# A change to a kernel

A Trainium2 kernel in raw Bass. Each change is traced through the code before it is run; then its result is given, and at the end why.

## The inputs

From the reference program:

~~~python
D_MODEL = 1024
BATCH = 1
SEQ = 512
DEPTH = 2
N_EVEN = (DEPTH + 1) // 2
N_ODD = DEPTH // 2
EPS = 1e-6
ROPE_THETA = 10000.0
NEG_INF = -1e30
TINY = 1e-30
FORCE_SCORE = 1e9
Q_BLOCK = 128
S5_WIDTH = D_MODEL // 2
S5_GROUP = 16
S5_GROUPS = S5_WIDTH // S5_GROUP
S5_STATE = 64
DT_MIN = 1e-3
DT_MAX = 1e-1
MLA_HEADS = 4
MLA_NOPE = 128
MLA_ROPE = 64
MLA_V = 128
MLA_WIDTH = MLA_HEADS * MLA_V
MLA_KV_RANK = D_MODEL // 4
MLA_Q_RANK = 3 * MLA_KV_RANK
EVEN_SPLITS = (S5_WIDTH, S5_WIDTH, MLA_Q_RANK, MLA_KV_RANK, MLA_ROPE, MLA_WIDTH)
EVEN_IN = sum(EVEN_SPLITS)
EVEN_MIX = S5_WIDTH + MLA_WIDTH
NSA_HEADS = 8
NSA_GROUPS = 2
NSA_REP = NSA_HEADS // NSA_GROUPS
NSA_DIM = 128
NSA_WIDTH = NSA_HEADS * NSA_DIM
NSA_KV = NSA_GROUPS * NSA_DIM
CMP_LEN = 32
CMP_STRIDE = 16
CMP_HIDDEN = 256
SEL_BLOCK = 64
SEL_TOP = 16
SEL_Q_CHUNK = 32
WINDOW = 512
ODD_SPLITS = (NSA_WIDTH, NSA_KV, NSA_KV, NSA_KV, NSA_KV, NSA_KV, NSA_KV, 3 * NSA_HEADS, NSA_WIDTH)
~~~

The reference program's inputs, by name, type and shape:

~~~text
x: float32 [1, 512, 1024]
c: float32 [1, 1024]
positions: int32 [1, 512]
pre_norm_g: float32 [2, 1024]
post_norm_g: float32 [2, 1024]
w_ada: float32 [2, 1024, 3072]
b_ada: float32 [2, 3072]
ev_w_in: float32 [1, 1024, 2624]
ev_lam_re: float32 [1, 32, 64]
ev_lam_im: float32 [1, 32, 64]
ev_log_dt: float32 [1, 32]
ev_b_re: float32 [1, 32, 64, 16]
ev_b_im: float32 [1, 32, 64, 16]
ev_c_re: float32 [1, 32, 16, 64]
ev_c_im: float32 [1, 32, 16, 64]
ev_d_skip: float32 [1, 32, 16]
ev_w_glu: float32 [1, 512, 512]
ev_b_glu: float32 [1, 512]
ev_q_norm_g: float32 [1, 768]
ev_kv_norm_g: float32 [1, 256]
ev_w_uq: float32 [1, 768, 768]
ev_w_ukv: float32 [1, 256, 1024]
ev_w_out: float32 [1, 1024, 1024]
od_w_in: float32 [1, 1024, 3608]
od_cmp_k_pe: float32 [1, 32, 128]
od_cmp_k_w1: float32 [1, 4096, 256]
od_cmp_k_w2: float32 [1, 256, 128]
od_cmp_v_pe: float32 [1, 32, 128]
od_cmp_v_w1: float32 [1, 4096, 256]
od_cmp_v_w2: float32 [1, 256, 128]
od_w_out: float32 [1, 1024, 1024]
~~~

## The kernel

This version passes the check below. Parts that the changes do not touch are left out, as marked.

~~~python
import concourse.bass as bass
from concourse import mybir
from contextlib import ExitStack
import math
import numpy as np
F32 = mybir.dt.float32
F32R = mybir.dt.float32r
I32 = mybir.dt.int32
ALU = mybir.AluOpType
ACT = mybir.ActivationFunctionType
AX = mybir.AxisListType
P = 128
S = 512
NT = S // P
D = 1024
KD = D // P
EPS = 1e-6
TINY = 1e-30
NEG = -1e30
W5 = 512
NG, NH, NP_ = 32, 16, 64
L = 8
NC = S // L
TAPS = L + 1
MH, NOPE, RO, MV = 4, 128, 64, 128
QR, KVR = 768, 256
EV_CQ, EV_KPE, EV_ZB = 2 * W5, 2 * W5 + QR + KVR, 2 * W5 + QR + KVR + RO
MSCALE = (NOPE + RO) ** -0.5
HN, GN, REP, DN = 8, 2, 4, 128
NW = HN * DN
OD_KC, OD_VC, OD_KS, OD_VS, OD_KW, OD_VW = (NW + i * GN * DN for i in range(6))
OD_GATE = NW + 6 * GN * DN
OD_Z = OD_GATE + 3 * HN
NSCALE = DN ** -0.5
CL, CS, CH = 32, 16, 256
NCMP = (S - CL) // CS + 1
SLOT = 2048
RING = 4
R0 = 4
C_GELU = math.sqrt(2.0 / math.pi)
PI_SAFE = 3.1415925
MAGIC = 12582912.0
TWO_PI = 2 * math.pi
PI_A = 6.28125
PI_B = float(np.float32(TWO_PI - 6.28125))
PI_C = TWO_PI - PI_A - PI_B
V_C, V_PRE, V_BADA, V_POST, V_QN, V_KVN, V_BGLU, V_DSK, V_N = 0, 8, 24, 72, 88, 94, 96, 100, 104
SEMS = """c_loaded half_ready col_done out_half w_loaded0 w_loaded1 w_loaded2 w_loaded3 vec_loaded const_loaded pos_loaded x_loaded lam_loaded
s5_loaded small_w_loaded ident_ready masks_ready pool_chain dve_chain act_chain colT_done col_ready sc_ready
mod_done mod_ready ssq_done msq_done rstd_ready xn_ready xT_done hT_act tab_abs tab_sin tab_cos
lam_exp lam_red lam_sin pw_ready stT_done st_act CT_done C_act BB_done B_ready GT_done GT_act
Kc_done Kc_act T_zero T_stored W1_ready G_ready
pj_done pj_act th_act z_pool u_stored u_back V_done z_dve zero_ready
Xs_ready Y_done Y_act YT_done y_skip y_sq y_arg y_tanh y_gelu glu_done glu_act ya_ready
cq_msq cq_rstd cq_scaled cqT_done cqT_act q_done q_act kv_done kv_act rope_done
s_done s_max s_exp s_scaled pt_done pt_act pt_dve o_dve out_done out_sq out_msq out_rstd out_gpg gpg_done gpg_ready
out_res kc_ready hid_done hid_tanh hid_sq hid_arg hid_ready cmp_done cmp_act cmp_rope cs_done cs_sub cs_exp cs_scaled
cpt_done cpt_act gate_act gate_ready stored v_act rope1 hT_dve pv_done mrow_act mcol_done macc_done kz_ready hidT_done hidT_act gT_done pad_ready rot_ready r8_ready wo_used w1_used w_hi w_lo mix_hi mix_lo h_hi h_lo gate_w""".split()
def build_trunk(nc, t):
    with ExitStack() as ctx:
        def sb(name, shape, dt=F32):
            return ctx.enter_context(nc.sbuf_tensor(name, shape, dt))
        sem = {n: ctx.enter_context(nc.semaphore(n)) for n in SEMS}
        bank = [ctx.enter_context(nc.psum_tensor(f"bank{i}", [P, 512], F32)) for i in range(8)]
        ident = sb("ident", [P, P])
        swap = sb("swap", [P, P])
        identb = sb("identb", [P, P], mybir.dt.bfloat16)
        cmaskb = sb("cmaskb", [P, P], mybir.dt.bfloat16)
        cmpmask = sb("cmpmask", [P, NT, NCMP])
        valid = sb("valid", [P, NT])
# ... lines 71 to 88 left out
        def sb_split(name, shape):
            full = sb(name, shape)
            return full, nc.alloc_sbuf_tensor_at(name + "_r", shape, F32R, offset=nc.sbuf_base - 4 * int(np.prod(shape[1:])))
# ... lines 92 to 107 left out
        ARENA = oMA + 512
        arena = sb("arena", [P, ARENA])
        arena0 = nc.sbuf_base - 4 * ARENA
        def at_r(name, off, *shape):
            return nc.alloc_sbuf_tensor_at(name, [P, *shape], F32R, offset=arena0 + 4 * off)
        def at(off, *shape):
            n = int(np.prod(shape))
            assert off + n <= ARENA, (off + n, ARENA)
            v = arena[:, off:off + n]
            if len(shape) == 2:
                v = v.rearrange("p (a b) -> p a b", a=shape[0])
            if len(shape) == 3:
                v = v.rearrange("p (a b c) -> p a b c", a=shape[0], b=shape[1])
            return v
        W1 = at(oW1, NG, TAPS * NH)
        GT = at(oGT, NG, P)
# ... lines 124 to 126 left out
        TP = at(oT, NG, P)
        NPW = 2 * TAPS + 2 * L + 2 * L + 3
# ... lines 129 to 131 left out
        BA, BB = at(oH + 1696, NG, NH), at(oH + 2208, NG, NH)
        Bb, iBb = at(oH + 2720, NG, NH), at(oH + 3232, NG, NH)
        C1, C2 = at(oH + 3744, NG, NH), at(oH + 4256, NG, NH)
        CN = Gc[0].rearrange("p a b -> p (a b)")[:, 0:512].rearrange("p (a b) -> p a b", a=4)
        U = at(oH, NG, NC)
# ... lines 137 to 164 left out
        vs, vw = at(8192, NT, GN * DN), at(9216, NT, GN * DN)
        R = [at(10240, CL, GN, NCMP), at(10240 + 1984, CL, GN, NCMP)]
# ... lines 167 to 169 left out
        NB = GN * NCMP
        hidT = [at(19424, 2, NB), at(19548, 2, NB)]
        kcT, kct = at(19920, GN, NCMP), at(19982, 2, NB)
        hid, hsq = [at(20592 + 256 * b, 2, P) for b in range(2)], [at(21104 + 256 * b, 2, P) for b in range(2)]
        vc = at(20106, GN, DN)
        gates = at(20362, NT, 3 * HN)
        cstat = at(20458, 4, 16)
        gT = at(21616, S)
        Pm1, PT1 = at(20592, 3, S), at(22128, 2, S)
        rt1, th1 = at(23152, 2, S), at(24176, 2, S)
        mix1 = at(25200, KD, S)
        xn1 = at(14336, NT, D)
        hlo1, hlo1r = mix1, at_r("hlo1_r", 25200, KD, S)
        mixr = [at_r("mix0_r", oGT, KD, S), hlo1r]
        w_high = [l0sr, at_r("w_high_r", 29296, SLOT)]
        sqj = at(oROT, 2, S)
        otmp1 = at(2048, 2, D)
        def cols(w, r0, nk, c0, c1):
            return w[r0:r0 + nk * P, c0:c1].rearrange("(k p) n -> p k n", p=P)
        ev_in, od_in = t["ev_w_in"][0], t["od_w_in"][0]
        loads = []
        def use(key, pieces, shape):
            loads.append((key, pieces, shape))
        def ada(l, j0, j1):
            for j in range(j0, j1):
                use(("ada", l, j), [(slice(0, 256), cols(t["w_ada"][l], 0, KD, 256 * j, 256 * j + 256))], (KD, 256))
        def colchunks(key, w, c0, n, r0=0, nk=KD, j0=0):
            for j in range(n // 256):
                use((key, j0 + j), [(slice(0, 256), cols(w, r0, nk, c0 + 256 * j, c0 + 256 * j + 256))], (nk, 256))
# ... lines 199 to 227 left out
            for j in range(4):
                use(("w1", b, j), [(slice(0, CH), cols(w1, 1024 * j, 8, 0, CH))], (8, CH))
        colchunks("z", od_in, OD_Z, 1024)
        colchunks("wout1", t["od_w_out"][0], 0, 1024)
        order = {key: n for n, (key, _, _) in enumerate(loads)}
        npieces = [len(p) for _, p, _ in loads]
        def loaded_count(n):
            return 16 * sum(npieces[m] for m in range(n % RING, n + 1, RING))
        def slot(key):
            n = order[key]
            nk, w = loads[n][2]
            return ring[:, n % RING, 0:nk * w].rearrange("p (k n) -> p k n", k=nk)
        SPLIT = [key for key, _, _ in loads if key[0] in ("wout0", "kc", "vc", "ks", "vs", "kw", "vw", "q", "z", "wout1")]
        sorder = {key: n for n, key in enumerate(SPLIT)}
        def hi(key):
            nk, w = loads[order[key]][2]
            return w_high[sorder[key] % 2][:, 0:nk * w].rearrange("p (k n) -> p k n", k=nk)
        def lo(key):
            nk, w = loads[order[key]][2]
            return ringr[:, order[key] % RING, 0:nk * w].rearrange("p (k n) -> p k n", k=nk)
        def split_high(act, a, key):
            n = sorder[key]
            w_ready(act, key)
            if n >= 2:
                name, count = last_use(SPLIT[n - 2])
                act.wait_ge(sem[name], count)
            a.copy(hi(key), slot(key)).then_inc(sem["w_hi"], 1)
        def split_low(dve, v, key):
            dve.wait_ge(sem["w_hi"], sorder[key] + 1)
            v.tensor_tensor(lo(key), slot(key), hi(key).bitcast(F32), ALU.subtract).then_inc(sem["w_lo"], 1)
        def next_split(n):
            if n == 0 or PJ1[n] == ("gate",) or PJ1[n][-1] % 2:
                return None
            key = weights1(PJ1[n])
            if PJ1[n - 1] != ("gate",) and weights1(PJ1[n - 1]) == key or key in (("q", 3), ("z", 0)):
                return None
            return SPLIT[sorder[key] + 1]
        def w_ready(eng, key):
            eng.wait_ge(sem[f"w_loaded{order[key] % RING}"], loaded_count(order[key]))
        scr_u = nc.dram_tensor("scr_u", (NG, NH, L, NC), F32, kind="Internal").ap()
        SB, TB, OB = [3, 4, 5], [6, 7], [1, 2]
        ssx, msx, rsx = st1[:, 0:4], st1[:, 4:8], st1[:, 8:12]
        ssq_c, msq_c, rst_c = st1[:, 12:28], st1[:, 28:36], st1[:, 36:44]
        sso, mso, rso = st1[:, 44:52], st1[:, 52:56], st1[:, 56:60]
        dtc = st1[0:32, 60:61]
        xin = t["x"][0].rearrange("(i p) d -> p i d", p=P)
        out = t["out"][0].rearrange("(i p) d -> i p d", p=P)
# ... lines 275 to 281 left out
        PJ1 = ([("cmp", kv, g) for kv in range(2) for g in range(GN)]
               + [x for br in range(2) for x in [("k", br, g) for g in range(GN)] + [("v", br, i) for i in range(NT)]]
               + [("q", f) for f in range(HN)] + [("gate",)] + [("z", f) for f in range(HN)])
        NJ0 = len(PJ0)
        QT = [("uqn", 0), ("uqn", 1), ("uqp", 0), ("uqn", 2), ("uqn", 3), ("uqp", 1)]
        def weights1(tile):
            kind = tile[0]
            if kind == "cmp":
                return (("kc", "vc")[tile[1]], 0)
            if kind == "k":
                return (("ks", "kw")[tile[1]], 0)
            if kind == "v":
                return (("vs", "vw")[tile[1]], 0)
            return (kind, tile[1] // 2)
# ... lines 296 to 317 left out
        def _(sp):
# ... lines 319 to 322 left out
            for n, (key, pieces, (nk, w)) in enumerate(loads):
# ... lines 324 to 326 left out
                for where, src in pieces:
                    sp.dma_start(slot(key)[:, :, where], src).then_inc(sem[f"w_loaded{n % RING}"], 16)
                if n == RING - 1:
                    sp.dma_start(xr[:], xin).then_inc(sem["x_loaded"], 16)
# ... lines 331 to 333 left out
            for i in range(NT):
                sp.wait_ge(sem["out_res"], 2 * (NT + i + 1))
                sp.dma_start(out[i], xr[:, i, :]).then_inc(sem["stored"], 16)
            sp.wait_ge(sem["stored"], 16 * NT)
        @block.gpsimd
        def _(pool):
            g = nc.gpsimd
            chain = [0]
            def link(ins):
                chain[0] += 1
                ins.then_inc(sem["pool_chain"], 1)
                pool.wait_ge(sem["pool_chain"], chain[0])
# ... lines 346 to 367 left out
            def rstd(l):
                for i in range(NT):
                    pool.wait_ge(sem["msq_done"], NT * l + i + 1)
                    g.tensor_tensor(rsx[:, i:i + 1], msx[:, i:i + 1], neghalf[:, 0:1], ALU.pow).then_inc(sem["rstd_ready"], 1)
            def residual(l):
                for i in range(NT):
                    pool.wait_ge(sem["out_msq"], NT * l + i + 1)
                    g.tensor_tensor(rso[:, i:i + 1], mso[:, i:i + 1], neghalf[:, 0:1], ALU.pow).then_inc(sem["out_rstd"], 1)
                    pool.wait_ge(sem["out_gpg"], 2 * (NT * l + i) + 1)
                    if l == 0 and i == 0:
                        pool.wait_ge(sem["x_loaded"], 32)
                    g.tensor_tensor(xr[:, i, 0:512], xr[:, i, 0:512], (otmp, otmp1)[l][:, i % 2, 0:512], ALU.add).then_inc(sem["out_res"], 1)
# ... lines 380 to 388 left out
            def silu2(z, tanh, n, first, f0=0):
                for f in range(f0, f0 + n):
                    pool.wait_ge(sem["th_act"], first + f - f0 + 1)
                    link(g.tensor_scalar(tanh[:, f % 2, :], tanh[:, f % 2, :], 1.0, None, ALU.add))
                    g.tensor_tensor(z[:, f, :], z[:, f, :], tanh[:, f % 2, :], ALU.mult).then_inc(sem["z_pool"], 1)
# ... lines 394 to 398 left out
            g.memset(vc, 0.0).then_inc(sem["pad_ready"], 1)
            pool.wait_ge(sem["hid_done"], 2)
            g.memset(PcT.rearrange("p h n -> p (h n)"), 0.0).then_inc(sem["pad_ready"], 1)
# ... lines 402 to 404 left out
        def _(act):
            a = nc.scalar
            chain = [0]
            def link(ins):
                chain[0] += 1
                ins.then_inc(sem["act_chain"], 1)
                act.wait_ge(sem["act_chain"], chain[0])
            X = lambda n: small[0:32, NPW + n, :]
# ... lines 413 to 445 left out
            def squares(l):
                for i in range(NT):
                    if l == 0 and i == 0:
                        act.wait_ge(sem["x_loaded"], 16)
                    if l == 1:
                        act.wait_ge(sem["out_res"], 2 * (i + 1))
                        act.wait_ge(sem["out_sq"], 2 * NT)
                        if i:
                            act.wait_ge(sem["ssq_done"], NT + i)
                    a.activation((hT[:, 2 * i:2 * i + 2, :] if l == 0 else sqj).rearrange("p k n -> p (k n)"), xr[:, i, :], ACT.Square, accum_out=ssx[:, i:i + 1]).then_inc(sem["ssq_done"], 1)
            def sines(n, sin_out, cos_out, sgn, r_ap, abs_ap):
                act.wait_ge(sem["tab_abs"], n + 1)
                a.activation(sin_out, r_ap, ACT.Sin, scale=sgn).then_inc(sem["tab_sin"], 1)
                a.activation(cos_out, abs_ap, ACT.Sin, scale=-1.0, bias=halfpi[:]).then_inc(sem["tab_cos"], 1)
            squares(0)
            def mod_rows(d0, d1):
                for d in range(d0, d1):
                    act.wait_ge(sem["mod_done"], 2 * d + 2)
                    if d >= 2:
                        act.wait_ge(sem["mcol_done"], d - 1)
                    a.copy(mrow[0:1, d % 2, :], bank[7 * (d % 2)][0:1, :]).then_inc(sem["mrow_act"], 1)
# ... lines 467 to 489 left out
            def hT_tiles(l):
                act.wait_ge(sem["mod_ready"], 3 + 3 * l)
                for k in range(0, KD, 2):
                    act.wait_ge(sem["xT_done"], KD * l + k + 1)
                    a.activation((hT, hlo1)[l][:, k, :], bank[k % 4][:, :], ACT.Identity, bias=mod[:, l, k:k + 1],
                                 scale=pre[:, l, k:k + 1]).then_inc(sem["hT_act"], 1)
                    if l == 1:
                        act.wait_ge(sem["hT_act"], 4 + k // 2 + 1)
                        a.copy(hTr[:, k, :], hlo1[:, k, :]).then_inc(sem["h_hi"], 1)
                        act.wait_ge(sem["hT_dve"], 4 + k // 2 + 1)
                        a.copy(hTr[:, k + 1, :], hlo1[:, k + 1, :]).then_inc(sem["h_hi"], 1)
            hT_tiles(0)
            def pj_wait(n):
                act.wait_ge(sem["pj_done"], n + 1)
            def z_tile(n, b, z, tanh, f, zn):
                pj_wait(n)
                if zn >= 2:
                    act.wait_ge(sem["z_pool"], zn - 1)
                link(a.copy(z[:, f, :], b[:, :]))
                a.activation(tanh[:, zn % 2, :], b[:, :], ACT.Tanh, scale=0.5).then_inc(sem["th_act"], 1)
            thj = th[:, 0, 0:256]
            def G_transposed(b0):
                for b in range(b0, b0 + 4):
                    act.wait_ge(sem["GT_done"], b + 1)
                    a.copy(GT[:, 4 * b:4 * b + 4, :].rearrange("p g n -> p (g n)"), bank[4 + b % 4][:, :]).then_inc(sem["GT_act"], 1)
# ... lines 515 to 528 left out
            for n, tile in enumerate(PJ0):
# ... lines 530 to 551 left out
                elif tile[0] == "kpe":
                    pj_wait(n)
                    a.copy(kpT, bank[n % 4][:, :]).then_inc(sem["pj_act"], 1)
                    act.wait_ge(sem["u_stored"], 64)
                    act.wait_ge(sem["r8_ready"], 1)
                    for s in range(L):
                        act.dma_start(U[NH * s:NH * s + NH, :, :], scr_u[:, :, s, :].rearrange("g h c -> h g c")).then_inc(sem["u_back"], 16)
# ... lines 559 to 577 left out
            for n in range(6):
                if n % 3 < 2:
                    act.wait_ge(sem["q_done"], n + 1)
                    a.copy(qnT[:, 2 * (n // 3) + n % 3, :], bank[n % 4][:, :]).then_inc(sem["q_act"], 1)
            for n in range(8):
                act.wait_ge(sem["kv_done"], n + 1)
                dst = knT[:, n, :] if n < 4 else vM[:, n - 4, :]
                a.copy(dst, bank[4 + n % 4][:, :]).then_inc(sem["kv_act"], 1)
            for f in range(4):
                act.wait_ge(sem["glu_done"], f + 1)
                a.activation(y2[:, f, :], bank[f][:, :], ACT.Tanh, scale=0.25, bias=hbg[:, f:f + 1]).then_inc(sem["glu_act"], 1)
            def mix_high(l, f, mix):
                if l == 0 and f < 4:
                    act.wait_ge(sem["ya_ready"], f + 1)
                else:
                    act.wait_ge(sem["o_dve"], f - 3 if l == 0 else MH + f + 1)
                a.copy(hTr[:, f, :], mix[:, f, :]).then_inc(sem["mix_hi"], 1)
            def attend(l, units, n0, Pb, PTb, nP, mix):
                N, per = len(units), len(units) // (MH, HN)[l]
                for n in range(N + 6):
# ... lines 598 to 610 left out
                    if 0 <= m < N and m % 2 == 0:
                        w = P * (units[m][1] + 1)
                        act.wait_ge(sem["pt_done"], n0 + m + 1)
                        if m >= 2:
                            act.wait_ge(sem["pv_done"], n0 + m - 1)
                        a.copy(PTb[:, m % 2, 0:w], bank[TB[m % 2]][:, 0:w]).then_inc(sem["pt_act"], 1)
            act.wait_ge(sem["rope_done"], 3)
            split_high(act, a, SPLIT[0])
# ... lines 619 to 621 left out
            def y_squares(l):
                for e in range(2):
                    for i in range(NT):
                        if e == 0:
                            act.wait_ge(sem["out_half"], l + 1)
                        else:
                            act.wait_ge(sem["out_done"], NT * l + i + 1)
                        n = NT * e + i
                        if n:
                            act.wait_ge(sem["out_sq"], 2 * NT * l + n)
                        a.activation(sqj[:, 0, :], bank[2 * i + e][:, :], ACT.Square, accum_out=sso[:, n:n + 1]).then_inc(sem["out_sq"], 1)
            y_squares(0)
            squares(1)
            for j in range(2):
                act.wait_ge(sem["gpg_done"], 3 + j)
                a.copy(gpg[:, 512 * j:512 * j + 512], bank[6 + j][:, :]).then_inc(sem["gpg_ready"], 1)
            act.wait_ge(sem["xn_ready"], 2 * NT)
            act.dma_start(th1[:, 0, :].bitcast(I32), t["positions"].to_broadcast([P, S])).then_inc(sem["pos_loaded"], 16)
            split_high(act, a, SPLIT[5])
            a.copy(wgate_hi[:], wgate[:]).then_inc(sem["gate_w"], 1)
            hT_tiles(1)
            sines(1, tabN[:, 1, :], tabN[:, 0, :], cst[:, 2:3], rt1[:, 0, :], rt1[:, 1, :])
            n0 = NJ0
            def hidden():
                for b in range(2):
                    src = bank[4 + b][0:NB, 0:CH].rearrange("p (e n) -> p e n", e=2)
                    if b == 1:
                        split_high(act, a, ("z", 0))
                        split_high(act, a, ("z", 1))
                    act.wait_ge(sem["hid_done"], b + 1)
                    a.copy(hid[b][0:NB], src).then_inc(sem["hid_sq"], 1)
                    a.activation(hsq[b][0:NB], src, ACT.Square).then_inc(sem["hid_sq"], 1)
                for b in range(2):
                    act.wait_ge(sem["hid_arg"], b + 1)
                    a.activation(hsq[b][0:NB], hsq[b][0:NB], ACT.Tanh, scale=C_GELU).then_inc(sem["hid_tanh"], 1)
            for n, tile in enumerate(PJ1):
                kind, b = tile[0], bank[n % 4]
                if next_split(n) and tile != ("z", 4):
                    split_high(act, a, next_split(n))
                if tile == ("z", 0):
                    hidden()
                if tile == ("z", 4):
                    for b2 in range(2):
                        act.wait_ge(sem["hidT_done"], b2 + 1)
                        a.copy(hidT[b2], bank[6 + b2][:, 0:P].rearrange("p (e n) -> p e n", e=2)[:, :, 0:NB]).then_inc(sem["hidT_act"], 1)
                    split_high(act, a, next_split(n))
                    act.wait_ge(sem["cmp_done"], 2)
                    act.wait_ge(sem["pad_ready"], 1)
                    a.mul(vc[0:NCMP].rearrange("p g n -> p (g n)"), bank[5][0:NCMP, 0:GN * DN], 0.5).then_inc(sem["cmp_act"], 1)
                if tile == ("z", 6):
                    for g in range(GN):
                        act.wait_ge(sem["cs_sub"], g + 1)
                        pc = Pc[g].rearrange("p a n -> p (a n)")
# ... lines 675 to 677 left out
                if kind == "v":
                    a.copy((vs, vw)[tile[1]][:, tile[2], :], b[:, 0:256]).then_inc(sem["v_act"], 1)
                elif kind == "gate":
                    a.activation(gT[0:3 * HN], b[0:3 * HN, :], ACT.Tanh, scale=0.5).then_inc(sem["gate_act"], 1)
                elif kind == "z":
                    z_tile(n0 + n, b, zT, th1, tile[1], 8 + tile[1])
            split_high(act, a, ("wout1", 1))
            act.wait_ge(sem["pad_ready"], 2)
            for h in range(HN):
                act.wait_ge(sem["cpt_done"], h + 1)
                a.copy(PcT[0:NCMP, h, :], bank[h % 2][0:NCMP, :]).then_inc(sem["cpt_act"], 1)
            attend(1, U1, N0, Pm1, PT1, 3, mix1)
            for j in range(2, 4):
# ... lines 691 to 693 left out
        def _(dve):
            v = nc.vector
            chain = [0]
            def link(ins):
                chain[0] += 1
                ins.then_inc(sem["dve_chain"], 1)
                dve.wait_ge(sem["dve_chain"], chain[0])
            X = lambda n: small[0:32, NPW + n, :]
# ... lines 702 to 708 left out
            def reduce_angle(k, r, ang, absr):
                link(v.tensor_scalar(k, ang, 1.0 / TWO_PI, MAGIC, ALU.mult, ALU.add))
                link(v.tensor_scalar(k, k, MAGIC, None, ALU.subtract))
                link(v.scalar_tensor_tensor(r, k, -PI_A, ang, ALU.mult, ALU.add))
                link(v.scalar_tensor_tensor(r, k, -PI_B, r, ALU.mult, ALU.add))
                link(v.scalar_tensor_tensor(r, k, -PI_C, r, ALU.mult, ALU.add))
                link(v.tensor_scalar(r, r, PI_SAFE, -PI_SAFE, ALU.min, ALU.max))
                return v.scalar_tensor_tensor(absr, r, -1.0, r, ALU.mult, ALU.max)
# ... lines 717 to 723 left out
            def mean_squares(l):
                for i in range(NT):
                    dve.wait_ge(sem["ssq_done"], NT * l + i + 1)
                    v.tensor_scalar(msx[:, i:i + 1], ssx[:, i:i + 1], 1.0 / D, EPS, ALU.mult, ALU.add).then_inc(sem["msq_done"], 1)
            def normalise(l, dst):
                for i in range(NT):
                    dve.wait_ge(sem["rstd_ready"], NT * l + i + 1)
                    v.tensor_scalar(dst[:, i, :], xr[:, i, :], rsx[:, i:i + 1], None, ALU.mult).then_inc(sem["xn_ready"], 1)
            tt = [at(oD + 2048 + 256 * q, 4, NP_) for q in range(4)]
            def cmul(o_re, o_im, a_re, a_im, b_re, b_im, n, last=False):
# ... lines 734 to 738 left out
                link(v.tensor_tensor(T3, a_im, b_re, ALU.mult))
                v.tensor_tensor(o_re, T0, T1, ALU.subtract).then_inc(sem["dve_chain"], 1)
                chain[0] += 1
                ins = v.tensor_tensor(o_im, T2, T3, ALU.add)
# ... lines 743 to 746 left out
            def sm(a0, n):
                return small[0:32, a0:a0 + n, :]
            def one(a0, n):
                return small[0:32, a0:a0 + 1, :].to_broadcast([32, n, NP_])
# ... lines 751 to 775 left out
            def square():
                cmul(sm(w_re, 1), sm(w_im, 1), sm(w_re, 1), sm(w_im, 1), sm(w_re, 1), sm(w_im, 1), 1)
# ... lines 778 to 797 left out
            def scales(l):
                v.scalar_tensor_tensor(pre[:, l, :], mod[:, l, KD:2 * KD], 1.0, col[:, V_PRE + KD * l:V_PRE + KD * l + KD], ALU.add, ALU.mult).then_inc(sem["mod_ready"], 1)
                v.tensor_tensor(gcol[:, l, :], mod[:, l, 2 * KD:], col[:, V_POST + KD * l:V_POST + KD * l + KD], ALU.mult).then_inc(sem["mod_ready"], 1)
            def modulation0():
                dve.wait_ge(sem["mcol_done"], 6)
                v.tensor_tensor(mod[:, 0, :], bank[1][:, 0:24], col[:, V_BADA:V_BADA + 24], ALU.add).then_inc(sem["mod_ready"], 1)
                dve.wait_ge(sem["mod_ready"], 1)
                scales(0)
# ... lines 806 to 818 left out
                    ins.then_inc(sem["macc_done"], 1)
            def modulation1():
                dve.wait_ge(sem["pj_act"], evac0[-1])
                v.tensor_tensor(mod[:, 1, :], m1raw[:], col[:, V_BADA + 24:V_BADA + 48], ALU.add).then_inc(sem["mod_ready"], 1)
                dve.wait_ge(sem["mod_ready"], 4)
                scales(1)
            modulation0()
            def hT_tiles(l):
                dve.wait_ge(sem["mod_ready"], 3 + 3 * l)
                for k in range(1, KD, 2):
                    dve.wait_ge(sem["xT_done"], KD * l + k + 1)
                    v.tensor_scalar((hT, hlo1)[l][:, k, :], bank[k % 4][:, :], pre[:, l, k:k + 1], mod[:, l, k:k + 1], ALU.mult, ALU.add).then_inc(sem["hT_dve"], 1)
                    if l == 1:
                        for k2 in (k - 1, k):
                            h_low(k2)
            def h_low(k):
                dve.wait_ge(sem["h_hi"], k + 1)
                v.tensor_tensor(hlo1r[:, k, :], hlo1[:, k, :], hTr[:, k, :].bitcast(F32), ALU.subtract).then_inc(sem["h_lo"], 1)
# ... lines 837 to 849 left out
            def powers(base, n, qq, rev):
                a_ = st[:, base:base + n, 8 * qq:8 * qq + 8]
                if rev:
                    a_ = a_[:, ::-1, :]
                return a_.rearrange("p t g -> p g t").unsqueeze(3).to_broadcast([P, 8, n, NH])
            def per_tap(m, n, qq):
                return m[:, 8 * qq:8 * qq + 8, :].unsqueeze(2).to_broadcast([P, 8, n, NH])
# ... lines 857 to 878 left out
                def co(base):
                    return st[:, base:base + L, gs].rearrange("p a g -> p g a").unsqueeze(3).to_broadcast([P, 16, L, L])
                def fi_(base):
                    return st[:, base:base + L, gs].rearrange("p b g -> p g b").unsqueeze(2).to_broadcast([P, 16, L, L])
# ... lines 883 to 891 left out
            v.tensor_scalar(rots[0:64], rots[0:64], -1.0, None, ALU.mult).then_inc(sem["rot_ready"], 1)
# ... lines 893 to 895 left out
            v.memset(r8b[:, :, 0:1], 0.0).then_inc(sem["r8_ready"], 1)
            dve.wait_ge(sem["r8_ready"], 1)
            dve.wait_ge(sem["rot_ready"], 1)
# ... lines 899 to 939 left out
            def rope(dst, x, cos, sin, q, tmp, scalar=1.0):
                A, B = tmp
                link(v.scalar_tensor_tensor(A, x, scalar, cos, ALU.mult, ALU.mult))
                for b0 in range(0, P, 2 * q):
                    lo, hi = slice(b0, b0 + q), slice(b0 + q, b0 + 2 * q)
                    link(v.scalar_tensor_tensor(B[lo], x[hi], scalar, sin[hi], ALU.mult, ALU.mult))
                    link(v.scalar_tensor_tensor(B[hi], x[lo], scalar, sin[lo], ALU.mult, ALU.mult))
                return v.tensor_tensor(dst, A, B, ALU.add)
# ... lines 948 to 951 left out
            v.tensor_copy(kz[64:128], kpT[64:128]).then_inc(sem["kz_ready"], 1)
            v.memset(kz[0:64], 0.0).then_inc(sem["kz_ready"], 1)
            dve.wait_ge(sem["kz_ready"], 1)
            v.memset(kpT[64:128], 0.0).then_inc(sem["kz_ready"], 1)
            for j in range(2):
                dve.wait_ge(sem["q_done"], 3 * j + 3)
# ... lines 958 to 966 left out
            def mix_low(l, f, mix):
                dve.wait_ge(sem["mix_hi"], 8 * l + f + 1)
                v.tensor_tensor(mixr[l][:, f, :], mix[:, f, :], hTr[:, f, :].bitcast(F32), ALU.subtract).then_inc(sem["mix_lo"], 1)
            def attend(l, units, n0, Pb, PTb, nP, heads, mix, z, gated):
                N, per = len(units), len(units) // heads
                f0 = (4, 0)[l]
                for n in range(N + 6):
# ... lines 974 to 993 left out
                    if 0 <= m < N and m % 2 == 1:
                        w = P * (units[m][1] + 1)
                        dve.wait_ge(sem["pt_done"], n0 + m + 1)
                        if m >= 2:
                            dve.wait_ge(sem["pv_done"], n0 + m - 1)
                        v.tensor_copy(PTb[:, m % 2, 0:w], bank[TB[m % 2]][:, 0:w]).then_inc(sem["pt_dve"], 1)
                    m = n - 4
                    if 0 <= m < N and (m + 1) % per == 0:
                        h = m // per
                        dve.wait_ge(sem["pv_done"], n0 + m + 1)
                        v.scalar_tensor_tensor(mix[:, f0 + h, :], bank[OB[h % 2]][:, :], 0.5, z[:, h, :], ALU.mult, ALU.mult).then_inc(sem["o_dve"], 1)
            dve.wait_ge(sem["z_pool"], 8)
# ... lines 1006 to 1029 left out
            hT_tiles(1)
            dve.wait_ge(sem["gate_w"], 1)
            v.tensor_tensor(wgater[:], wgate[:], wgate_hi[:].bitcast(F32), ALU.subtract).then_inc(sem["gate_w"], 1)
            dve.wait_ge(sem["pos_loaded"], 32)
            ang = th1[:, 0, :]
            link(v.tensor_copy(rt1[:, 1, :], ang.bitcast(I32)))
            link(v.tensor_scalar(ang, rt1[:, 1, :], cst[:, 0:1], None, ALU.mult))
            reduce_angle(rt1[:, 1, :], rt1[:, 0, :], ang, rt1[:, 1, :]).then_inc(sem["tab_abs"], 1)
            dve.wait_ge(sem["tab_cos"], 2)
            link(v.tensor_scalar(tabN[:, 2:4, :].rearrange("p a n -> p (a n)"), tabN[:, 0:2, :].rearrange("p a n -> p (a n)"), NSCALE, None, ALU.mult))
            n0 = len(PJ0)
            rt = (rt1[:, 0, :], rt1[:, 1, :])
            for n, tile in enumerate(PJ1):
                kind, b = tile[0], bank[n % 4]
                if kind != "z" and next_split(n):
                    split_low(dve, v, next_split(n))
                if kind in ("cmp", "k", "q"):
                    dve.wait_ge(sem["pj_done"], n0 + n + 1)
                if kind == "cmp":
                    kv, gg = tile[1:]
                    for e in range(2):
                        ins = v.tensor_tensor(R[kv][:, CS * e:CS * e + CS, gg, :],
                                              b[:, CS * e:CS * e + CS * NCMP].rearrange("p (n l) -> p l n", l=CS),
                                              peT[:, CL * kv + CS * e:CL * kv + CS * e + CS].unsqueeze(2).to_broadcast([P, CS, NCMP]), ALU.add)
                        ins.then_inc(sem["kc_ready"], 1)
                elif kind == "k":
                    rope((ksT, kwT)[tile[1]][:, tile[2], :], b[:, :], tabN[:, 2, :], tabN[:, 3, :], 64, rt).then_inc(sem["rope1"], 1)
                    dve.wait_ge(sem["rope1"], sum(x[0] in ("k", "q") for x in PJ1[:n + 1]))
                elif kind == "q":
                    rope(qT[:, tile[1], :], b[:, :], tabN[:, 0, :], tabN[:, 1, :], 64, rt).then_inc(sem["rope1"], 1)
                    dve.wait_ge(sem["rope1"], sum(x[0] in ("k", "q") for x in PJ1[:n + 1]))
            dve.wait_ge(sem["gT_done"], 1)
            v.tensor_scalar(gates.rearrange("p i n -> p (i n)"), bank[6][:, 0:NT * 3 * HN], 0.5, 0.5, ALU.mult, ALU.add).then_inc(sem["gate_ready"], 1)
            split_low(dve, v, ("z", 0))
            for b in range(2):
                dve.wait_ge(sem["hid_sq"], 2 * (b + 1))
                hv, qv = hid[b][0:NB], hsq[b][0:NB]
                link(v.tensor_scalar(qv, qv, 0.044715, 1.0, ALU.mult, ALU.add))
                v.tensor_tensor(qv, qv, hv, ALU.mult).then_inc(sem["hid_arg"], 1)
            for b in range(2):
                hv, qv = hid[b][0:NB], hsq[b][0:NB]
                dve.wait_ge(sem["hid_tanh"], b + 1)
                v.scalar_tensor_tensor(hv, qv, 1.0, hv, ALU.add, ALU.mult).then_inc(sem["hid_ready"], 1)
            split_low(dve, v, ("z", 1))
            split_low(dve, v, ("z", 2))
            dve.wait_ge(sem["cmp_done"], 1)
# ... lines 1076 to 1079 left out
            split_low(dve, v, ("wout1", 0))
            dve.wait_ge(sem["gate_ready"], 1)
            for b in range(GN):
                pc4 = Pc[b].rearrange("p (r i) n -> p r i n", r=REP)
# ... lines 1084 to 1106 left out
        def _(pe):
# ... lines 1108 to 1111 left out
            def mod_row(d):
                if d >= 2:
                    pe.wait_ge(sem["mrow_act"], d - 1)
                for j in (2 * d, 2 * d + 1):
                    key = ("ada", 0, j)
                    w_ready(pe, key)
                    for k in range(KD):
                        ins = m.matmul(bank[7 * (d % 2)][0:1, 256 * (j % 2):256 * (j % 2) + 256], sc[:, k:k + 1], slot(key)[:, k, :],
                                       start=k == 0, stop=k == KD - 1)
                    ins.then_inc(sem["mod_done"], 1)
            def mod_cols(d):
                pe.wait_ge(sem["mrow_act"], d + 1)
                for f in range(4):
                    ins = m.transpose(bank[1][:, 4 * d + f:4 * d + f + 1], mrow[0:1, d % 2, P * f:P * f + P], ident[0:1, 0:1])
                ins.then_inc(sem["mcol_done"], 1)
            pe.wait_ge(sem["sc_ready"], 2)
            mod_row(0)
# ... lines 1129 to 1153 left out
            def gate_rows(l):
                pe.wait_ge(sem["mod_ready"], 3 + 3 * l)
                if l == 0:
                    pe.wait_ge(sem["C_act"], 3)
                else:
                    pe.wait_ge(sem["out_gpg"], 2 * NT)
                for k in range(KD):
                    ins = m.matmul(bank[6 + k // 4][:, P * (k % 4):P * (k % 4) + P], gcol[:, l, k:k + 1].to_broadcast([P, P]), ident[:], start=True, stop=True)
                    if k % 4 == 3:
                        ins.then_inc(sem["gpg_done"], 1)
# ... lines 1164 to 1175 left out
                        pe.wait_ge(sem["hT_dve"], 4 * l + (k - 5) // 2 + 1)
# ... lines 1177 to 1181 left out
            def h_ready(l):
                pe.wait_ge(sem["hT_act"], 4 * (l + 1))
                pe.wait_ge(sem["hT_dve"], 4 * (l + 1))
# ... lines 1185 to 1187 left out
            def f_tile(b, w, c0, rhs=hT, nk=KD):
                for k in range(nk):
                    ins = m.matmul(b[:, :], w[:, k, c0:c0 + P], rhs[:, k, :], start=k == 0, stop=k == nk - 1)
                return ins
            def t_tile(b, w, i, n):
                for k in range(KD):
                    ins = m.matmul(b, hT[:, k, P * i:P * i + P], w[:, k, 0:n], start=k == 0, stop=k == KD - 1)
                return ins
            def s5_transposes(b0):
                for b in range(b0, b0 + 4):
                    if b % 2 == 0:
                        pe.wait_ge(sem["G_ready"], b // 2 + 1)
                    if b == 0:
                        pe.wait_ge(sem["st_act"], 8)
                        pe.wait_ge(sem["gpg_ready"], 2)
                    if b >= 4:
                        pe.wait_ge(sem["GT_act"], b - 3)
                    for g in range(4):
                        ins = m.transpose(bank[4 + b % 4][:, P * g:P * g + P], Gc[(b // 2) % 2][:, 4 * (b % 2) + g, :], ident[:])
                    ins.then_inc(sem["GT_done"], 1)
            def s5_kernels(b0):
                for b in range(b0, b0 + 4):
                    pe.wait_ge(sem["W1_ready"], b // 2 + 1)
                    pe.wait_ge(sem["GT_act"], min(8, b + 5))
                    if b >= 4:
                        pe.wait_ge(sem["Kc_act"], b - 3)
                    for g in range(4):
                        ins = m.matmul(bank[4 + b % 4][0:NH, P * g:P * g + P], Bb[:, 4 * b + g, :], W1[:, 4 * b + g, 0:L * NH], start=True, stop=True)
                    ins.then_inc(sem["Kc_done"], 1)
            def s5_states():
                pe.wait_ge(sem["u_back"], 16 * L)
                pe.wait_ge(sem["GT_act"], 8)
                pe.wait_ge(sem["Kc_act"], 8)
                for b in range(4):
                    for g in range(8):
                        ins = m.matmul(bank[4 + b][:, NC * g:NC * g + NC], GT[:, 8 * b + g, :], U[:, 8 * b + g, :], start=True, stop=True)
                    ins.then_inc(sem["V_done"], 1)
# ... lines 1225 to 1237 left out
            def s5_features():
                pe.wait_ge(sem["Y_act"], 8)
                for f in range(4):
                    for s in range(L):
                        ins = m.transpose(bank[4 + f][:, NC * s:NC * s + NC], Yc[:, s, P * f:P * f + P], ident[0:NC, 0:NC])
                    ins.then_inc(sem["YT_done"], 1)
            def pj_free(n):
                if n >= 4:
                    kinds = [x[0] for x in PJ0[:n - 3]]
                    nz = sum(x in ("za", "zb") for x in kinds)
                    last = PJ0[n - 4][0]
                    if last in ("za", "zb"):
                        pe.wait_ge(sem["th_act"], nz)
                    else:
                        pe.wait_ge(sem["pj_act"], evac0[n - 4])
# ... lines 1253 to 1264 left out
                    pe.wait_ge(sem["macc_done"], 2 * tile[1] + 2)
# ... lines 1266 to 1316 left out
            def attend(units, n0, scores, Pb, PTb, heads, h0, values, extra):
                N, per = len(units), len(units) // heads
                def evacuated(m_):
                    pe.wait_ge(sem[("pt_act", "pt_dve")[m_ % 2]], n0 // 2 + m_ // 2 + 1)
                for n in range(N + 3):
# ... lines 1322 to 1338 left out
                    if u >= 0:
# ... lines 1340 to 1349 left out
                        for j in range(i + 1):
                            ins = m.matmul(dst, values(h, b, j), PTb[:, u % 2, P * j:P * j + P], start=first and j == 0, stop=last_b and j == i)
                        ins.then_inc(sem["pv_done"], 1)
            def scores0(dst, h, i, b, w):
                m.matmul(dst[:, 0:w], qnT[:, h, P * i:P * i + P], knT[:, h, 0:w], start=True, stop=False)
                m.matmul(dst[:, 0:w], qpT[:, h // 2, P * i:P * i + P], (kpT, kz)[h % 2][:, 0:w], start=False, stop=False)
# ... lines 1356 to 1358 left out
            pe.wait_ge(sem["rope_done"], 3)
            pe.wait_ge(sem["kz_ready"], 3)
            pe.wait_ge(sem["glu_act"], 4)
            attend(U0, 0, scores0, Pm, PT, MH, 0, lambda h, b, j: vM[:, j, P * h:P * h + P], None)
            def three(dst, ah, al, bh, bl, start, stop):
                m.matmul(dst, ah, bh, start=start, stop=False)
                m.matmul(dst, ah, bl, start=False, stop=False)
                return m.matmul(dst, al, bh, start=False, stop=stop)
            def output(l):
                for j in range(4):
                    key = (f"wout{l}", j)
                    pe.wait_ge(sem["w_lo"], sorder[key] + 1)
                    for ks in ([range(KD - 1), range(KD - 1, KD)] if j == 0 else [range(KD)]):
                        if j == 0:
                            pe.wait_ge(sem["mix_lo"], 8 * l + ks[-1] + 1)
                        if j == 0 and ks[0] == 0:
                            pe.wait_ge(sem["o_dve"], (MH, MH + HN)[l])
# ... lines 1376 to 1384 left out
                    if j in (0, 2):
                        ins.then_inc(sem["wo_used"], 1)
            output(0)
            gate_rows(1)
            x_transposes(1, xn1)
            def pj1_free(n):
                if n < 4:
                    pe.wait_ge(sem[("hT_act", "hT_dve")[n % 2]], 4 + n // 2 + 3)
                    return
                done = PJ1[:n - 3]
                kind = PJ1[n - 4][0]
                count = sum(x[0] == kind for x in done)
                if kind == "cmp":
                    pe.wait_ge(sem["kc_ready"], 2 * count)
                elif kind in ("k", "q"):
                    pe.wait_ge(sem["rope1"], sum(x[0] in ("k", "q") for x in done))
                elif kind == "v":
                    pe.wait_ge(sem["v_act"], count)
                elif kind == "gate":
                    pe.wait_ge(sem["gate_act"], 1)
                else:
                    pe.wait_ge(sem["th_act"], 8 + count)
            def hidden():
                pe.wait_ge(sem["kc_ready"], 8)
                for b in range(2):
                    for j in range(4):
                        key = ("w1", b, j)
                        w_ready(pe, key)
                        for l in range(8):
                            ins = m.matmul(bank[4 + b][0:NB, 0:CH], R[b][:, 8 * j + l, :, :].rearrange("p g n -> p (g n)"),
                                           slot(key)[:, l, :], start=j + l == 0, stop=j == 3 and l == 7)
                        if j < 3:
                            ins.then_inc(sem["w1_used"], 1)
                    ins.then_inc(sem["hid_done"], 1)
            def compressed():
                pe.wait_ge(sem["small_w_loaded"], 80)
                for b in range(2):
                    pe.wait_ge(sem["hid_ready"], b + 1)
                    for e in range(2):
                        ins = m.transpose(bank[6 + b][:, 64 * e:64 * e + NB], hid[b][0:NB, e, :], ident[0:NB, 0:NB])
                    ins.then_inc(sem["hidT_done"], 1)
                pe.wait_ge(sem["hidT_act"], 2)
                for e in range(2):
                    ins = m.matmul(bank[4][:, 0:NB], w2[:, 0, e, :], hidT[0][:, e, :], start=e == 0, stop=e == 1)
# ... lines 1429 to 1434 left out
            def compressed_scores():
                pe.wait_ge(sem["cmp_rope"], 1)
                pe.wait_ge(sem["rope1"], 12)
                for g in range(GN):
                    for r in range(REP):
                        for i in range(NT):
                            c0 = NCMP * (NT * r + i)
                            ins = m.matmul(bank[6 + g][:, c0:c0 + NCMP], qT[:, REP * g + r, P * i:P * i + P], kcT[:, g, :], start=True, stop=True)
                    ins.then_inc(sem["cs_done"], 1)
            for n, tile in enumerate(PJ1):
                if tile == ("z", 0):
                    hidden()
                    pe.wait_ge(sem["gate_act"], 1)
                    for i in range(NT):
                        ins = m.transpose(bank[6][:, 24 * i:24 * i + 24], gT[0:24, P * i:P * i + P], ident[0:24, 0:24])
                    ins.then_inc(sem["gT_done"], 1)
                if tile == ("z", 4):
                    pe.wait_ge(sem["gate_ready"], 1)
                    compressed()
                if tile == ("z", 6):
# ... lines 1455 to 1457 left out
                if kind == "gate":
                    pe.wait_ge(sem["gate_w"], 2)
                else:
                    key = weights1(tile)
                    pe.wait_ge(sem["w_lo"], sorder[key] + 1)
                for k in range(KD):
                    if n == 0:
                        pe.wait_ge(sem["h_lo"], k + 1)
                    first, last = k == 0, k == KD - 1
                    if kind == "gate":
# ... lines 1468 to 1476 left out
            for h in range(HN):
                if h % REP == 0:
                    pe.wait_ge(sem["cs_scaled"], h // REP + 1)
                if h >= 2:
                    pe.wait_ge(sem["cpt_act"], h - 1)
                for i in range(NT):
                    ins = m.transpose(bank[h % 2][0:NCMP, P * i:P * i + P], Pc[h // REP][:, NT * (h % REP) + i, :], ident[:])
                ins.then_inc(sem["cpt_done"], 1)
            def scores1(dst, h, i, b, w):
                m.matmul(dst[:, 0:w], qT[:, h, P * i:P * i + P], (ksT, kwT)[b][:, h // REP, 0:w], start=True, stop=False)
            def extra(dst, h, i):
                m.matmul(dst, vc[:, h // REP, :], PcT[:, h, P * i:P * i + P], start=True, stop=False)
            pe.wait_ge(sem["v_act"], 8)
            pe.wait_ge(sem["cmp_act"], 1)
            pe.wait_ge(sem["cpt_act"], HN)
            attend(U1, N0, scores1, Pm1, PT1, HN, MH, lambda h, b, j: (vs, vw)[b][:, j, DN * (h // REP):DN * (h // REP) + DN], extra)
            output(1)
_INS = ['x', 'c', 'positions', 'pre_norm_g', 'post_norm_g', 'w_ada', 'b_ada', 'ev_w_in', 'ev_lam_re', 'ev_lam_im', 'ev_log_dt',
# ... lines 1495 to 1497 left out
def _constants():
    f = np.float32
    half_n, half_m = DN // 2, RO // 2
    inv = lambda half: (f(10000.0) ** (-np.arange(half, dtype=f) / f(half))).astype(f)
    p = np.arange(P)
    return np.stack([inv(half_n)[p % half_n], inv(half_m)[p % half_m], np.where(p < half_n, f(1), f(-1)),
                     np.where(p % RO < half_m, f(1), f(-1))], axis=1).astype(f)
def kernel(**inputs):
# ... lines 1506 to 1511 left out
    for name in _INS:
        a = _np.ascontiguousarray(inputs[name])
        arrays[f"in_{name}"] = a
        t[name] = nc.dram_tensor(f"in_{name}", a.shape, _mybir.dt.from_np(a.dtype), kind="ExternalInput").ap()
    arrays["in_cst"] = _constants()
    t["cst"] = nc.dram_tensor("in_cst", (P, 4), F32, kind="ExternalInput").ap()
    t["out"] = nc.dram_tensor("out_0", (1, S, D), F32, kind="ExternalOutput").ap()
# ... lines 1519 to 1522 left out
~~~

## The check

Each version is built for the chip and then run in the instruction-level simulator with its race detector on. The run must end, and the outputs must be finite and agree with the reference within bounds. A version can fail by a data race, a semaphore race, a deadlock, NaN or inf, wrong values, a read of memory that it has not written, or a refusal by the build. The simulator fills memory that was never written with NaN and refuses most reads of bytes that still belong to an earlier tile.

## Change 1, to the kernel above

~~~diff
--- before.py
+++ after.py
@@ -55,7 +55,7 @@
 cq_msq cq_rstd cq_scaled cqT_done cqT_act q_done q_act kv_done kv_act rope_done
 s_done s_max s_exp s_scaled pt_done pt_act pt_dve o_dve out_done out_sq out_msq out_rstd out_gpg gpg_done gpg_ready
 out_res kc_ready hid_done hid_tanh hid_sq hid_arg hid_ready cmp_done cmp_act cmp_rope cs_done cs_sub cs_exp cs_scaled
-cpt_done cpt_act gate_act gate_ready stored v_act rope1 hT_dve pv_done mrow_act mcol_done macc_done kz_ready hidT_done hidT_act gT_done pad_ready rot_ready r8_ready wo_used w1_used w_hi w_lo mix_hi mix_lo h_hi h_lo gate_w""".split()
+cpt_done cpt_act gate_act gate_ready stored v_act rope1 hT_dve pv_done mrow_act mcol_done macc_done kz_ready hidT_done hidT_act gT_done pad_ready rot_ready r8_ready wo_used w1_used w_hi w_lo R_hi R_lo mix_hi mix_lo h_hi h_lo gate_w""".split()
 def build_trunk(nc, t):
     with ExitStack() as ctx:
         def sb(name, shape, dt=F32):
@@ -182,6 +182,8 @@
         hlo1, hlo1r = mix1, at_r("hlo1_r", 25200, KD, S)
         mixr = [at_r("mix0_r", oGT, KD, S), hlo1r]
         w_high = [l0sr, at_r("w_high_r", 29296, SLOT)]
+        Rr = at_r("R_r", 10240, 2, CL * NB)
+        R_high = at_r("R_high", 14336, 2, CL * NB)
         sqj = at(oROT, 2, S)
         otmp1 = at(2048, 2, D)
         def cols(w, r0, nk, c0, c1):
@@ -237,7 +239,7 @@
             n = order[key]
             nk, w = loads[n][2]
             return ring[:, n % RING, 0:nk * w].rearrange("p (k n) -> p k n", k=nk)
-        SPLIT = [key for key, _, _ in loads if key[0] in ("wout0", "kc", "vc", "ks", "vs", "kw", "vw", "q", "z", "wout1")]
+        SPLIT = [key for key, _, _ in loads if key[0] in ("wout0", "kc", "vc", "ks", "vs", "kw", "vw", "q", "w1", "z", "wout1")]
         sorder = {key: n for n, key in enumerate(SPLIT)}
         def hi(key):
             nk, w = loads[order[key]][2]
@@ -259,7 +261,7 @@
             if n == 0 or PJ1[n] == ("gate",) or PJ1[n][-1] % 2:
                 return None
             key = weights1(PJ1[n])
-            if PJ1[n - 1] != ("gate",) and weights1(PJ1[n - 1]) == key or key in (("q", 3), ("z", 0)):
+            if PJ1[n - 1] != ("gate",) and weights1(PJ1[n - 1]) == key:
                 return None
             return SPLIT[sorder[key] + 1]
         def w_ready(eng, key):
@@ -645,9 +647,8 @@
             def hidden():
                 for b in range(2):
                     src = bank[4 + b][0:NB, 0:CH].rearrange("p (e n) -> p e n", e=2)
-                    if b == 1:
-                        split_high(act, a, ("z", 0))
-                        split_high(act, a, ("z", 1))
+                    for key in [("w1", b, j) for j in range(1, 4)] + [("w1", 1, 0) if b == 0 else ("z", 0)]:
+                        split_high(act, a, key)
                     act.wait_ge(sem["hid_done"], b + 1)
                     a.copy(hid[b][0:NB], src).then_inc(sem["hid_sq"], 1)
                     a.activation(hsq[b][0:NB], src, ACT.Square).then_inc(sem["hid_sq"], 1)
@@ -656,10 +657,14 @@
                     a.activation(hsq[b][0:NB], hsq[b][0:NB], ACT.Tanh, scale=C_GELU).then_inc(sem["hid_tanh"], 1)
             for n, tile in enumerate(PJ1):
                 kind, b = tile[0], bank[n % 4]
+                if tile == ("z", 0):
+                    hidden()
                 if next_split(n) and tile != ("z", 4):
                     split_high(act, a, next_split(n))
-                if tile == ("z", 0):
-                    hidden()
+                if tile == ("q", 0):
+                    for b2 in range(2):
+                        act.wait_ge(sem["kc_ready"], 4 * b2 + 4)
+                        a.copy(R_high[:, b2, :], R[b2].rearrange("p l g n -> p (l g n)")).then_inc(sem["R_hi"], 1)
                 if tile == ("z", 4):
                     for b2 in range(2):
                         act.wait_ge(sem["hidT_done"], b2 + 1)
@@ -1043,6 +1048,10 @@
                 kind, b = tile[0], bank[n % 4]
                 if kind != "z" and next_split(n):
                     split_low(dve, v, next_split(n))
+                if tile[0] == "q" and tile[1] in (1, 2):
+                    b2 = tile[1] - 1
+                    dve.wait_ge(sem["R_hi"], b2 + 1)
+                    v.tensor_tensor(Rr[:, b2, :], R[b2].rearrange("p l g n -> p (l g n)"), R_high[:, b2, :].bitcast(F32), ALU.subtract).then_inc(sem["R_lo"], 1)
                 if kind in ("cmp", "k", "q"):
                     dve.wait_ge(sem["pj_done"], n0 + n + 1)
                 if kind == "cmp":
@@ -1058,9 +1067,10 @@
                 elif kind == "q":
                     rope(qT[:, tile[1], :], b[:, :], tabN[:, 0, :], tabN[:, 1, :], 64, rt).then_inc(sem["rope1"], 1)
                     dve.wait_ge(sem["rope1"], sum(x[0] in ("k", "q") for x in PJ1[:n + 1]))
+            for key in SPLIT[sorder[("w1", 0, 1)]:sorder[("z", 0)] + 1]:
+                split_low(dve, v, key)
             dve.wait_ge(sem["gT_done"], 1)
             v.tensor_scalar(gates.rearrange("p i n -> p (i n)"), bank[6][:, 0:NT * 3 * HN], 0.5, 0.5, ALU.mult, ALU.add).then_inc(sem["gate_ready"], 1)
-            split_low(dve, v, ("z", 0))
             for b in range(2):
                 dve.wait_ge(sem["hid_sq"], 2 * (b + 1))
                 hv, qv = hid[b][0:NB], hsq[b][0:NB]
@@ -1405,14 +1415,15 @@
                 else:
                     pe.wait_ge(sem["th_act"], 8 + count)
             def hidden():
-                pe.wait_ge(sem["kc_ready"], 8)
                 for b in range(2):
+                    pe.wait_ge(sem["R_lo"], b + 1)
                     for j in range(4):
                         key = ("w1", b, j)
-                        w_ready(pe, key)
+                        pe.wait_ge(sem["w_lo"], sorder[key] + 1)
                         for l in range(8):
-                            ins = m.matmul(bank[4 + b][0:NB, 0:CH], R[b][:, 8 * j + l, :, :].rearrange("p g n -> p (g n)"),
-                                           slot(key)[:, l, :], start=j + l == 0, stop=j == 3 and l == 7)
+                            ls = slice(NB * (8 * j + l), NB * (8 * j + l) + NB)
+                            ins = three(bank[4 + b][0:NB, 0:CH], R_high[:, b, ls], Rr[:, b, ls],
+                                        hi(key)[:, l, :], lo(key)[:, l, :], j + l == 0, j == 3 and l == 7)
                         if j < 3:
                             ins.then_inc(sem["w1_used"], 1)
                     ins.then_inc(sem["hid_done"], 1)
~~~

### Trace

1. The hunks in order.
 - SEMS gains `R_hi` and `R_lo`.
 - `Rr` is an F32R view at arena word 10240, and `R_high` one at 14336. Each is [P, 2, CL * NB].
 - `SPLIT` gains the eight `w1` keys, so every later `sorder` value rises by 8.
 - `next_split` drops the exclusion of ("q", 3) and ("z", 0).
 - ACT `hidden()` splits four keys per b. The call moves ahead of the `next_split` copy, and at ("q", 0) ACT copies R to `R_high`.
 - DVE subtracts into `Rr` at q tiles 1 and 2. After the loop it runs `split_low` from ("w1", 0, 1) to ("z", 0).
 - PE `hidden()` swaps the `kc_ready` and `w_ready` waits for `R_lo` and `w_lo`, and uses `three` into banks 4 and 5.

2. Does the semaphore list overflow? The printed string holds about 140 names, and two are added. It fits.

3. Do the views coincide? NB = 2 * 31 = 62, so CL * NB = 32 * 62 = 1984. R[0] is words 10240..12223 and R[1] is 12224..14207. `Rr[:, 1]` begins at 10240 + 1984 = 12224, which is the same bytes. R is ordered (l, g, n), so the flat slice `NB * (8 * j + l)` is exactly R[b][:, 8j+l, :, :]. For j=0, l=0 it is 0:62; for j=2, l=0 it is 992:1054; for j=3, l=7 it is 1922:1984. The indexing holds.

4. Where does `R_high` land? It spans 14336..18303. Printed neighbours: `xn1` is 14336..18431, R ends at 14207, `hidT` begins at 19424, and vs/vw end at 10239. `xn1` feeds the layer 1 transposes. `kc_ready` at 4 follows layer 1 projections that waited on every `h_lo`, hence on all eight transposed tiles, so `xn1` is dead by then. The places of qT, zT, ksT, kwT, Pc and PcT are left out. An overlap with qT would clash with rope writes. An overlap with zT would be harmless, because `z_tile` comes after `hidden()` has waited for `hid_done` 2. Nothing printed shows a conflict.

5. The R handshake. DVE writes R at the cmp tiles, two increments each: 4 after kv=0, 8 after kv=1. ACT at ("q", 0) waits for `4 * b2 + 4`, that is 4 then 8, and copies. DVE at q1 waits `R_hi` 1 and writes `Rr[:, 0]`; at q2 it waits 2. Is DVE's read of its own earlier R write ordered? ACT's copy waited on the completion increment and DVE waits on ACT, so the chain covers it, and it covers ACT's read before the in-place overwrite too. PE waits `R_lo` b+1, which also implies `R_hi` b+1 for its `R_high` reads. These are ordered.

6. The split sequence. With wout0 0..3, SPLIT[5] as vc, and q taken to load before w1, the indices are q 10..13, w1 14..21, z 22..25, wout1 26..29. The q loads are in omitted lines; the printed tail is w1, z, wout1. ACT calls: q0→11, q2→12, q4→13, q6→14. Then `hidden` b=0 does 15, 16, 17, 18, and b=1 does 19, 20, 21, 22. Then z0→23, z2→24, z4→25 and z6→26. The gate tile gives None, and z0 passes the test because its predecessor is the gate. No key is skipped or repeated, so `w_hi` equals sorder + 1 at each.

7. DVE calls: q6 gives 14, then the new loop gives 15..22, then `("z", 1)` and `("z", 2)` give 23 and 24. The old `("z", 0)` call is removed and is now the loop's last key. Later calls are partly left out and unchanged. The order matches ACT's.

8. Could the ring and high buffers deadlock? Index 14 on ACT waits for the last use of 12 (q2), meaning tile q5. PE reaches q5 on earlier splits and ropes. Index 15 waits for tile q7. PE's q7 needs only `w_lo` 14, issued by DVE at q4, and a bank freed by q3's rope. Index 16 waits for w1(0,0), and PE can run that with `R_lo` 1 and `w_lo` 15, both done by DVE inside its loop. Index 18 waits for w1(0,2), which needs `w_lo` 17; DVE is then only doing these subtractions. PE needs no result of ACT's `hid_done` tail to go on with b=1. `last_use` is partly left out; the existing increments `w1_used` and `hid_done` still follow each key's last matmul.

9. Second half: ACT takes 19 (w1(1,1)) after copying `hid[0]`, and 20 waits for w1(1,0). Index 22 waits for w1(1,2), `w1_used` 6. PE's w1(1,2) needs `w_lo` 21, available from 20 on ACT. Then `hid_done` 2 arrives. ACT next waits `hid_arg`, which DVE gives after index 22, the gate values and `hid_sq`. The gate values need `gT_done`. PE sends it after `hidden()` and `gate_act`, and ACT's gate activation precedes `hidden()`. No cycle appears.

10. Moving ("z", 1) after the tanh: PE z0 and z1 need only index 22. z2 needs `w_lo` 24; ACT splits index 23 after `hidden()` with `hid_done` 2 met, and DVE subtracts after `hid_ready`. Index 24 waits for tile z1. ACT's z0 evacuation needs `pj_done`, which PE can give. At z4 PE waits for `gate_ready` and `hid_ready`, both earlier on DVE. The wait chain advances.

11. Ring slots: `lo` overwrites the slot in place after `w_hi`, so ACT's read of the full value has completed. `split_high` still does `w_ready`, so removing PE's own `w_ready` leaves the chain load → ACT → DVE → PE. The slot is refilled only after PE's use.

12. Does the PcT memset on Pool still wait long enough? It waits for `hid_done` 2, now attached to the last of three matmuls. TensorE matmuls complete in program order, so all `Rr` and `R_high` reads have ended.

13. Removing `kc_ready` 8: was it guarding banks 4 and 5? `R_lo` and `w_lo` come from later points of the same DVE queue than the cmp tiles, so they are stronger.

14. Accumulation: start holds only at j + l == 0 on the first product, since `three` passes start to one matmul, and stop only at j=3, l=7 on the last. The Trainium skill's PSUM page says one such first matmul clears the bank's bits over the written quadrants; output rows 0..61 cover two quadrants, and the same rows recur each time. Output is 256 fp32 columns in one bank.

15. Legality and values: all four operands are F32R in SBUF, [128, 62] by [128, 256]. `hi` and `lo` for w1 are 8 * 256 = 2048 words, equal to SLOT. `three` is defined in the same PE function before `hidden` is called. High·high + high·low + low·high loses only low·low, which is small. The subtraction has same-shape [P, 1984] operands on the same partitions.

16. Weighing: no printed line yields a race, a stall or a bad value. The riskiest access is ACT's write of `R_high` at 14336 during q0. `act.wait_ge(sem["kc_ready"], 4 * b2 + 4)` closes it against `xn1`; against unseen arena names it stays open. The forecast is a pass, with a data race or wrong values through that overlap as the remaining risk.

Verdict before the run: it passes the check (chance of passing: 80 in 100).

### Result

The version passed the check.

## Why change 1 passed

A near version deadlocked:

~~~text
DeadlockException: Deadlock detected!
simulate(): machine quiescent with 65 timeline(s) still parked — deadlock:
  core 0 I-191: parked on SemWait { wait: SyncWait { sync_type: semaphore, id: 232, ant_name: Some("w1_used"), wait_mode: sem_ge_imm, wait_value: Some(2), wait_reg: None }, receive_overhead_ns: 0 }
  core 0 I-2495: parked on SemWait { wait: SyncWait { sync_type: semaphore, id: 227, ant_name: Some("gT_done"), wait_mode: sem_ge_imm, wait_value: Some(1), wait_reg: None }, receive_overhead_ns: 7 }
[cut]
~~~

From that version to this one:

~~~diff
--- before.py
+++ after.py
@@ -1068,8 +1068,8 @@
                     rope(qT[:, tile[1], :], b[:, :], tabN[:, 0, :], tabN[:, 1, :], 64, rt).then_inc(sem["rope1"], 1)
                     dve.wait_ge(sem["rope1"], sum(x[0] in ("k", "q") for x in PJ1[:n + 1]))
+            for key in SPLIT[sorder[("w1", 0, 1)]:sorder[("z", 0)] + 1]:
+                split_low(dve, v, key)
             dve.wait_ge(sem["gT_done"], 1)
             v.tensor_scalar(gates.rearrange("p i n -> p (i n)"), bank[6][:, 0:NT * 3 * HN], 0.5, 0.5, ALU.mult, ALU.add).then_inc(sem["gate_ready"], 1)
-            for key in SPLIT[sorder[("w1", 0, 1)]:sorder[("z", 0)] + 1]:
-                split_low(dve, v, key)
             for b in range(2):
                 dve.wait_ge(sem["hid_sq"], 2 * (b + 1))
~~~

The easiest place to break is the order on VectorE after the projection loop. The code fixes it. PE's `hidden()` runs all eight w1 keys before it transposes gT and increments `gT_done`, and each key now waits for `w_lo` at `sorder[key] + 1`. DVE must therefore finish those subtractions before it blocks on `gT_done`.

This version does so: `for key in SPLIT[sorder[("w1", 0, 1)]:sorder[("z", 0)] + 1]:` stands ahead of `dve.wait_ge(sem["gT_done"], 1)`.

With w1 at 14..21, the last split before the loop is index 14, so `w_lo` is 15. PE can run w1(0,0) and raise `w1_used` to 1, but w1(0,1) needs `w_lo` 16. In the near version DVE first waits for `gT_done`. The message shows that wait parked at 1, and another parked on `w1_used` 2, which w1(0,1) would supply. The engine of I-191 is not named. It is likely ACT's split of index 17 or a ring refill, and either is a consequence.

Moving the loop breaks the cycle. ACT supplies each `w_hi` within its own `hidden()`, and every last use it awaits needs from DVE only values, such as `w_lo` and `R_lo`, that DVE gives in that loop or earlier. The gate values follow afterwards. No chip run is shown.

The trace in hindsight. The forecast was right. Steps 7 to 9 decided it: DVE's loop gives indices 15..22, DVE is "only doing these subtractions" while PE advances, and `gT_done` comes after PE's `hidden()`. The trace did not say outright that placing the loop before the `gT_done` wait is what matters, though its order uses that fact. Recounted: SEMS holds 142 names, R views span 1984 words each, and `R_high` ends at 18303.

Steps 4, 6, 8 and 12 leaned on left-out lines: arena places, the q loads, `last_use` and PcT's place. The run found no fault from an overlap or a missing key. Step 15's remark that only low·low is lost assumes an F32R rounding that is not printed; the outputs stayed within bounds in the simulator.

To carry over. When a matmul's operands start to depend on another engine's split, check that this engine issues every such split before it waits for a semaphore that the matmul's engine raises only afterwards.
